# A change to a kernel

A Trainium2 kernel in Tile. Each change is traced through the code before it is run; then its result is given, and at the end why.

## The inputs

From the reference program:

~~~python
D_MODEL = 1024
BATCH = 1
SEQ = 256
DEPTH = 2
F32 = jnp.float32
CTX_LEN = 256
GRID_W = 64
HEAD_DIM = 64
GROUP_WIDTH = D_MODEL // 4
BLOCK = 128
NORM_EPS = 1e-6
ROPE_BASE = 10000.0
SWA_HEADS = GROUP_WIDTH // HEAD_DIM
SWA_KV_HEADS = SWA_HEADS // 2
WINDOW = 128
RET_HEADS = GROUP_WIDTH // HEAD_DIM
RET_CHUNK = 128
DIFF_HEADS = GROUP_WIDTH // HEAD_DIM
DIFF_DIM = HEAD_DIM // 2
LRU_WIDTH = GROUP_WIDTH
LRU_BLOCKS = 4
LRU_BLOCK = LRU_WIDTH // LRU_BLOCKS
CONV_WIDTH = 4
LRU_C = 8.0
D_FF = 2816
N_EXPERTS = 8
TOP_K = 2
D_FF_EXPERT = 3584
PROJ_WIDTHS = (
    SWA_HEADS * HEAD_DIM, SWA_KV_HEADS * HEAD_DIM, SWA_KV_HEADS * HEAD_DIM,
    RET_HEADS * HEAD_DIM, RET_HEADS * HEAD_DIM, RET_HEADS * HEAD_DIM, RET_HEADS * HEAD_DIM,
    DIFF_HEADS * 2 * DIFF_DIM, DIFF_HEADS * 2 * DIFF_DIM, DIFF_HEADS * HEAD_DIM,
    LRU_WIDTH, LRU_WIDTH)
D_IN = sum(PROJ_WIDTHS)
kernel_name = 'hybrid_parallel_heads_dit_block'
~~~

The reference program's inputs, by name, type and shape:

~~~text
x: float32 [1, 256, 1024]
c: float32 [1, 1024]
ctx: float32 [1, 256, 1024]
c_ctx: float32 [1024]
w_ada: float32 [2, 1024, 6144]
b_ada: float32 [2, 6144]
g_norm1: float32 [2, 1024]
g_norm2: float32 [2, 1024]
w_in: float32 [2, 1024, 2816]
w_out: float32 [2, 1024, 1024]
attn_sink: float32 [2, 4]
ret_decay_logit: float32 [2, 2, 4]
ret_gn: float32 [2, 256]
diff_lambda: float32 [2, 4, 32]
diff_gn: float32 [2, 256]
conv_w: float32 [2, 4, 256]
conv_b: float32 [2, 256]
lru_wa: float32 [2, 2, 4, 64, 64]
lru_ba: float32 [2, 2, 256]
lru_wx: float32 [2, 2, 4, 64, 64]
lru_bx: float32 [2, 2, 256]
lru_lambda: float32 [2, 2, 256]
ffn_w1: float32 [1, 1024, 2816]
ffn_w3: float32 [1, 1024, 2816]
ffn_w2: float32 [1, 2816, 1024]
moe_router: float32 [1, 1024, 8]
moe_w1: float32 [1, 8, 1024, 3584]
moe_w3: float32 [1, 8, 1024, 3584]
moe_w2: float32 [1, 8, 3584, 1024]
final_norm: float32 [1024]
~~~

## The kernel

This version passes the check below. Parts that the changes do not touch are left out, as marked.

~~~python
import math
from contextlib import ExitStack
import numpy as np
import concourse.bass as bass
import concourse.tile as tile
from concourse import mybir
F32 = mybir.dt.float32
F32R = mybir.dt.float32r
I32 = mybir.dt.int32
U32 = mybir.dt.uint32
AF = mybir.ActivationFunctionType
ALU = mybir.AluOpType
AX = mybir.AxisListType
PSUM = bass.MemoryType.PSUM
P = 128
D = 1024
KT = D // P
NL = 256
NT = 512
HD = 64
WINDOW = 128
EPS = 1e-6
FF = 2816
NF = FF // P
HF = NF // 2
NE = 8
FE = 3584
NCH = FE // 512
CAPS = ((128,), (128, 64), (128,), (128,), (128,), (64,), (64,), (64,))
BIG = {5: ((0, 2), (1, 5)), 6: ((2, 1), (3, 3), (4, 5)), 7: ((5, 1), (6, 4))}
OVER = tuple(sum(c) for c in CAPS)
NEG = -1e30
GELU_C = math.sqrt(2.0 / math.pi)
_LC = {}
# ... lines 35 to 43 left out
NCST = _off
_TA = {n: i * P for i, n in enumerate(("ident", "ones", "half", "r64", "r32"))}
NTA = P * len(_TA)
_TR = {n: i * P for i, n in enumerate(("iota", "iota64", "fold"))}
NTR = P * len(_TR)
NTS = P + 24
_TM = {"ma": 0, "mb": P, "cosA": 256, "sinA": 512, "cosR": 768, "sinR": 1024, "cosD": 1280, "sinD": 1536}
NTM = 1792
class Net:
    def __init__(self, ctx, tc, I, out):
        self.ctx, self.tc, self.nc, self.I, self.out = ctx, tc, tc.nc, I, out
        nc = self.nc
        self.uid = 0
        self.const = ctx.enter_context(tc.tile_pool(name="const", bufs=1))
        self.cst = self.const.tile([P, NCST], F32, name="cst")
        self.tab = self.const.tile([P, NTA], F32, name="tab")
        self.X = self.const.tile([P, KT, NT], F32, name="X")
        self.mod = [self.const.tile([P, 48, 2], F32, name=f"mod{l}") for l in range(2)]
        self.amp = [[self.const.tile([P, KT, 2], F32, name=f"amp{l}{i}") for i in range(2)] for l in range(2)]
        self.sc = self.const.tile([P, KT, 32], F32, name="sc")
# ... lines 64 to 68 left out
    def load_x(self):
        for h in range(2):
            self.nc.sync.dma_start(self.X[:, 4 * h:4 * h + 4], self.I["xT"][:, 4 * h:4 * h + 4])
    def nm(self, s):
        self.uid += 1
        return f"{s}_{self.uid}"
    def c(self, name, l=0, i=None, n=1):
        o, w = _LC[l, name]
        return self.cst[:, o:o + w] if i is None else self.cst[:, o + i:o + i + n]
    def t(self, name, n=P):
        if name in _TR:
            return self.tabr[:, _TR[name]:_TR[name] + n]
        return self.tab[:, _TA[name]:_TA[name] + n]
    def stile(self, tag, dt, base, i):
        n = self.nr[i]
        self.nr[i] += 1
        more = self.extra[1 + i] if self.extra else 0
        own = n % (base + more) >= base
        pool, bufs, t = (self.extra[0], more, tag + "x") if own else (self.stream, base, tag)
        return pool, dict(tag=t, bufs=bufs)
    def raw(self, src, n=2048):
        pool, kw = self.stile("raw", F32, 3, 0)
        t = pool.tile([P, 2048], F32, name=self.nm("raw"), **kw)
        self.nc.sync.dma_start(t[:, :n], src)
        return t
    def split(self, t, n=2048, step=1024):
        out = []
        for c in range(0, n, step):
            m = min(step, n - c)
            pool, kw = self.stile("w", F32R, 3, 1)
            hi = pool.tile([P, 1024], F32R, name=self.nm("whi"), **{**kw, "tag": kw["tag"] + "hi"})
            lo = pool.tile([P, 1024], F32R, name=self.nm("wlo"), **{**kw, "tag": kw["tag"] + "lo"})
            self.nc.scalar.activation(hi[:, :m], t[:, c:c + m], AF.Copy)
            self.nc.vector.tensor_sub(lo[:, :m], t[:, c:c + m], hi[:, :m].bitcast(F32))
            out.append((hi, lo))
        return out
    def weights(self, src, n=2048, step=1024):
        return self.split(self.raw(src, n), n, step)
    def to_parts(self, hi, lo, src):
        self.nc.scalar.activation(hi, src, AF.Copy)
        self.nc.vector.tensor_sub(lo, src, hi.bitcast(F32))
    def mm3(self, out, lhi, llo, rhi, rlo, first, last):
        mm = self.nc.tensor.matmul
        mm(out, llo, rhi, start=first, stop=False)
        mm(out, lhi, rlo, start=False, stop=False)
        mm(out, lhi, rhi, start=False, stop=last)
    def silu_c(self):
        nc = self.nc
        nc.vector.memset(self.sc, 0.0)
        cc = self.c("c")
        th = self.const.tile([P, 16], F32, name="thc")
        nc.scalar.activation(th, cc, AF.Tanh, scale=0.5)
        nc.vector.scalar_tensor_tensor(th, th, 1.0, cc, ALU.add, ALU.mult)
        nc.vector.tensor_scalar(self.sc[:, :, 0:2], th.rearrange("p (k s) -> p k s", s=2), 0.5, None, ALU.mult)
    def scratch(self, pool, bufs):
        return lambda name: pool.tile([P, 512], F32, tag="t", name=self.nm(name), bufs=bufs)
    def ada(self, l, g, scratch):
        nc = self.nc
        st = {}
        def step(k):
            if k == 0:
                st["ps"] = self.ps.tile([P, 512], F32, tag="ada", name=self.nm("ada"), bufs=1)
            w = self.raw(self.I["ada"][l, g, k])
            for j in range(4):
                nc.tensor.matmul(st["ps"][32 * j:32 * j + 32, :], self.sc[:, k, :], w[:, j * 512:(j + 1) * 512],
                                 start=k == 0, stop=k == KT - 1)
        def last():
            sb = scratch()("adas")
            nc.scalar.activation(sb, st["ps"], AF.Copy)
            pt = self.ps.tile([P, 512], F32, tag="tp", name=self.nm("adat"))
            for j in range(4):
                nc.tensor.transpose(pt[:, j * P:(j + 1) * P], sb[:, j * P:(j + 1) * P], self.t("ident"))
# ... lines 141 to 152 left out
    def tick(self, n=1):
        for _ in range(n):
            if self.bg:
                self.bg.pop(0)()
    def mcol(self, l, i, k, s):
        return self.mod[l][:, i * 8 + k, s:s + 1]
    def rstd(self, n, pool):
        nc = self.nc
        acc = pool("nacc")
        for k in range(KT):
            if k == 0:
                nc.scalar.activation(acc[:, :n], self.X[:, k, :n], AF.Square)
                continue
            sq = pool("nsq")
            nc.scalar.activation(sq[:, :n], self.X[:, k, :n], AF.Square)
            nc.vector.tensor_add(acc[:, :n], acc[:, :n], sq[:, :n])
        return self.inv_rms(acc, n, 1.0 / D, 1, pool)
    def inv_rms(self, sq, n, scale, halves, pool):
        nc = self.nc
# ... lines 172 to 174 left out
        pc = self.ps.tile([P, 512], F32, tag="tp", name=self.nm("nms"))
        for t in range(nt):
            nc.tensor.matmul(pc[:, t * halves:(t + 1) * halves], sq[:, t * P:(t + 1) * P], cols, start=True, stop=True)
        r = self.const.tile([P, 8], F32, tag="rs", name=self.nm("rs"), bufs=2)
        nc.scalar.activation(r[:, :nt * halves], pc[:, :nt * halves], AF.Sqrt, bias=self.c("eps"), scale=scale)
        nc.vector.reciprocal(r[:, :nt * halves], r[:, :nt * halves])
        pr = self.ps.tile([P, 512], F32, tag="tp", name=self.nm("nrb"))
        dg = pool("dg")
        for h in range(halves):
            for t in range(nt):
                i = t * halves + h
                if i % 4 == 0 and i:
                    dg = pool("dg")
                d = dg[:, (i % 4) * P:(i % 4 + 1) * P]
                nc.vector.tensor_scalar(d, self.t("ident"), r[:, i:i + 1], None, ALU.mult)
                nc.tensor.matmul(pr[h * w:(h + 1) * w, t * P:(t + 1) * P], self.t("ones", w), d, start=True, stop=True)
        return pr
    def norm_mod(self, l, i, n, pool, hhi, hlo, y):
        nc = self.nc
        r = self.rstd(n, pool)
        for k in range(KT):
            nc.vector.tensor_mul(y[:, k, :n], self.X[:, k, :n], r[:, :n])
            for s in range(n // NL):
                v = y[:, k, s * NL:(s + 1) * NL]
                a, b = self.amp[l][i][:, k, s:s + 1], self.mcol(l, 3 * i, k, s)
                if hhi is not None:
                    nc.scalar.activation(hhi[:, k, s * NL:(s + 1) * NL], v, AF.Identity, scale=a, bias=b)
                nc.vector.tensor_scalar(v, v, a, b, ALU.mult, ALU.add)
            if hhi is not None:
                nc.vector.tensor_sub(hlo[:, k, :n], y[:, k, :n], hhi[:, k, :n].bitcast(F32))
    def mixers(self, l):
        nc, tc, I = self.nc, self.tc, self.I
        full = l == 0
        nq = NT if full else NL
        with ExitStack() as cx:
            mp = cx.enter_context(tc.tile_pool(name=f"mix{l}", bufs=1))
            hhi = self.hp.tile([P, KT, NT], F32R, tag="hhi", name=f"hhi{l}")
            hlo = self.hp.tile([P, KT, NT], F32R, tag="hlo", name=f"hlo{l}")
            self.tm = mp.tile([P, NTM], F32, name=f"tm{l}")
            bd = mp.tile([P, 8, P], F32, name=f"bd{l}")
            self.mp = mp
            o = mp.tile([P, KT, NT], F32, name=f"o{l}")
# ... lines 217 to 223 left out
            cols = self.small(l)
            if not full:
                self.bg = self.route_start(l)
            def proj(w, i, n):
                hi, lo = w[i]
                ps = self.ps.tile([P, 512], F32, tag="mm", name=self.nm("pp"))
                for k in range(KT):
                    s = slice(k * P, (k + 1) * P)
                    self.mm3(ps[:, :n], hi[:, s], lo[:, s], hhi[:, k, :n], hlo[:, k, :n], k == 0, k == KT - 1)
                return ps
            def pair(j, n):
                w = self.weights(I["win"][l, j])
                self.tick()
                return [proj(w, i, n) for i in range(2)]
            V = mp.tile([P, 4, 640], F32, name=f"V{l}")
            mm = nc.tensor.matmul
            for ch in range(2):
                pv = [self.ps.tile([P, 512], F32, tag=t, name=self.nm("pv")) for t in ("mm", "mm", "sc", "sc")]
                for kh in range(2):
                    for q, (hi, lo) in enumerate(self.weights(I["winv"][l, ch, kh], 1280, 640)):
                        for tt in range(4):
                            ts = slice(tt * P, (tt + 1) * P)
                            for kk in range(2):
                                k = 4 * kh + 2 * q + kk
                                ws = slice(kk * 320, (kk + 1) * 320)
                                mm(pv[tt][:, :320], hhi[:, k, ts], lo[:, ws], start=k == 0, stop=False)
                                mm(pv[tt][:, :320], hhi[:, k, ts], hi[:, ws], start=False, stop=False)
                                mm(pv[tt][:, :320], hlo[:, k, ts], hi[:, ws], start=False, stop=k == KT - 1)
                for tt in range(4):
                    nc.scalar.activation(V[:, tt, ch * 320:(ch + 1) * 320], pv[tt][:, :320], AF.Copy)
            lx = [self.lru_in(l, j, ps) for j, ps in enumerate(pair(0, NT))]
            ly = [self.gelu_in(ps, nq) for ps in pair(1, nq)]
            for j in range(2):
                self.lru(l, j, lx[j], ly[j], bd, cols, o[:, 6 + j, :], full)
            dq = [self.rope(ps, nq, 32 ** -0.5, "D", "r32") for ps in pair(2, nq)]
            dk = [self.rope(ps, NT, 1.0, "D", "r32") for ps in pair(3, NT)]
            self.diff(l, dq, dk, V, cols, o, full)
            rq = [self.rope(ps, nq, 1.0, "R", "r64") for ps in pair(4, nq)]
            rk = [self.rope(ps, NT, HD ** -0.5, "R", "r64") for ps in pair(5, NT)]
            rg = [self.silu_in(ps, nq) for ps in pair(6, nq)]
            self.retention(l, rq, rk, rg, V, cols, o, full)
            aq = [self.rope(ps, nq, HD ** -0.5, "A", "r64") for ps in pair(7, nq)]
            w = self.weights(I["wink"][l], 1024)
            ak = self.rope(proj(w, 0, NT), NT, 1.0, "A", "r64")
            self.swa(l, aq, ak, V, cols, o, full)
            if l == 0:
                self.tick(18)
            ohi = self.hp.tile([P, KT, NT], F32R, tag="hhi", name=f"ohi{l}")
            olo = self.hp.tile([P, KT, NT], F32R, tag="hlo", name=f"olo{l}")
            for k in range(KT):
                self.to_parts(ohi[:, k, :nq], olo[:, k, :nq], o[:, k, :nq])
            for j in range(4):
                w = self.weights(I["wout"][l, j])
                for i in range(2):
                    m = 2 * j + i
                    hi, lo = w[i]
                    ps = self.ps.tile([P, 512], F32, tag="mm", name=self.nm("po"))
                    for k in range(KT):
                        s = slice(k * P, (k + 1) * P)
                        self.mm3(ps[:, :nq], hi[:, s], lo[:, s], ohi[:, k, :nq], olo[:, k, :nq], k == 0, k == KT - 1)
                    self.residual(l, 2, m, ps, nq)
                    if not full:
                        self.route_step(l, m)
            if not full:
                self.route(l)
    def residual(self, l, i, m, ps, n):
        for s in range(n // NL):
            sl = slice(s * NL, (s + 1) * NL)
            self.nc.vector.scalar_tensor_tensor(self.X[:, m, sl], ps[:, sl], self.mcol(l, i, m, s),
                                                self.X[:, m, sl], ALU.mult, ALU.add)
    SLOTS = dict(qk=10, a=8, p=5, pt=3, n=3, hn=2)
    def T(self, name, tag="a"):
        return self.mp.tile([P, 520], F32, tag=tag, name=self.nm(name), bufs=self.SLOTS[tag])[:, :512]
    def S(self, name, n=1, bufs=4):
        return self.mp.tile([P, n], F32, tag=f"s{n}", name=self.nm(name), bufs=bufs)
    def softplus_neg(self, out, z, n):
        nc = self.nc
        w = self.mp.tile([P, 5, n], F32, tag="spn", name=self.nm("spn"), bufs=2)
# ... lines 302 to 305 left out
        nc.scalar.activation(e, e, AF.Exp)
        nc.vector.tensor_scalar(s, e, 2.0, None, ALU.add)
        nc.vector.reciprocal(s, s)
        nc.vector.tensor_mul(s, s, e)
        nc.vector.tensor_mul(s2, s, s)
        nc.vector.tensor_scalar(q, s2, 2.0 / 17, 2.0 / 15, ALU.mult, ALU.add)
        for d in (13, 11, 9, 7, 5, 3, 1):
            nc.vector.tensor_mul(q, q, s2)
            nc.vector.tensor_scalar(q, q, 2.0 / d, None, ALU.add)
        nc.vector.tensor_mul(q, q, s)
        nc.vector.tensor_add(out, q, a)
    def small(self, l):
        nc, mp = self.nc, self.mp
        r = {}
        sp2 = mp.tile([P, 2, 4], F32, name=f"sp2{l}")
# ... lines 321 to 324 left out
        hb = mp.tile([P, 8], F32, name=f"hb{l}")
# ... lines 326 to 328 left out
        lg = mp.tile([P, 4, 8], F32, name=f"lg{l}")
# ... lines 330 to 334 left out
        lam = mp.tile([P, 4], F32, name=f"lam{l}")
        dl2 = mp.tile([P, 2, 32], F32, name=f"dl2{l}")
# ... lines 337 to 341 left out
        self.lam_init = 0.8 - 0.6 * math.exp(-0.3 * l)
        nc.vector.tensor_scalar(lam[:, 2:3], lam[:, 2:3], self.lam_init, None, ALU.add)
        r["lam"] = lam[:, 2:3]
        gn = mp.tile([P, 4], F32, name=f"gn{l}")
# ... lines 346 to 349 left out
    def decay(self, h, lg, dist):
        nc = self.nc
        dpos, dneg, dl = dist
        W = []
        a = self.T("wa")[:, :384]
        nc.vector.tensor_scalar(a, dpos, lg[:, 0, h:h + 1], None, ALU.mult)
        nc.vector.scalar_tensor_tensor(a, dneg, lg[:, 0, 4 + h:5 + h], a, ALU.mult, ALU.add)
        nc.scalar.activation(a, a, AF.Exp)
        nc.vector.scalar_tensor_tensor(a, dl, 0.0, a, ALU.is_equal, ALU.add)
        W.append(a)
        a = self.T("wa")[:, :384]
# ... lines 361 to 366 left out
    def tmv(self, name):
        return self.tm[:, _TM[name]:_TM[name] + NL]
    def rope(self, ps, n, scale, kind, rot):
        nc = self.nc
        q = self.T("rp", "qk")
        nc.scalar.activation(q[:, :n], ps[:, :n], AF.Copy, scale=scale)
        pr = self.ps.tile([P, 512], F32, tag="tp", name=self.nm("rot"))
        nc.tensor.matmul(pr[:, :NL], self.t(rot), q[:, :NL], start=True, stop=True)
        m = self.T("rm", "n")
        nc.vector.tensor_mul(m[:, :NL], pr[:, :NL], self.tmv("sin" + kind))
        nc.vector.tensor_mul(q[:, :NL], q[:, :NL], self.tmv("cos" + kind))
        nc.vector.tensor_add(q[:, :NL], q[:, :NL], m[:, :NL])
        return q
    def silu_in(self, ps, n):
        nc = self.nc
        g = self.T("sg", "qk")
        nc.scalar.activation(g[:, :n], ps[:, :n], AF.Tanh, scale=0.5)
        nc.vector.scalar_tensor_tensor(g[:, :n], g[:, :n], 1.0, ps[:, :n], ALU.add, ALU.mult)
        return g
    def gelu_in(self, ps, n):
        nc = self.nc
        y, z = self.T("gy"), self.T("gz", "n")
        nc.scalar.activation(y[:, :n], ps[:, :n], AF.Copy)
        nc.scalar.activation(z[:, :n], ps[:, :n], AF.Square)
        nc.vector.tensor_scalar(z[:, :n], z[:, :n], 0.044715, 1.0, ALU.mult, ALU.add)
        nc.vector.tensor_mul(z[:, :n], z[:, :n], y[:, :n])
        nc.scalar.activation(z[:, :n], z[:, :n], AF.Tanh, scale=GELU_C)
        nc.vector.scalar_tensor_tensor(y[:, :n], z[:, :n], 1.0, y[:, :n], ALU.add, ALU.mult)
        return y
    def lru_in(self, l, j, ps):
        nc = self.nc
        xp = self.mp.tile([P, 520], F32, tag="a", name=self.nm("xp"), bufs=self.SLOTS["a"])
# ... lines 399 to 404 left out
        w = self.c("convw", l)
        nc.vector.tensor_scalar(uv, xp[:, :, 0:256], w[:, 4 * j:4 * j + 1], self.c("convb", l, j), ALU.mult, ALU.add)
        for t in range(1, 4):
            nc.vector.scalar_tensor_tensor(uv, xp[:, :, t:t + 256], w[:, 4 * j + t:4 * j + t + 1], uv, ALU.mult, ALU.add)
        return u
    def lru(self, l, j, u, gl, bd, cols, o, full):
# ... lines 411 to 413 left out
        for d in range(2):
            th = []
            for g in range(2):
                ps = self.ps.tile([P, 512], F32, tag="mm", name=self.nm("gate"))
# ... lines 418 to 445 left out
    def head_rstd(self, y, n):
        nc = self.nc
        sq = self.T("hq", "hn")
        nc.scalar.activation(sq[:, :n], y[:, :n], AF.Square)
        return self.inv_rms(sq, n, 1.0 / HD, 2, lambda name: self.T(name, "n"))
    def transpose_p(self, p, nk):
        nc = self.nc
        pt = self.ps.tile([P, 512], F32, tag="tp", name=self.nm("ptp"))
        for i in range(nk):
            nc.tensor.transpose(pt[:, i * P:(i + 1) * P], p[:, i * P:(i + 1) * P], self.t("ident"))
        t = self.T("pt", "pt")
        nc.scalar.activation(t[:, :nk * P], pt[:, :nk * P], AF.Copy)
        return t
    def blocks(self, full):
        return [(0, 0, 4), (P, 0, 4)] + ([(2 * P, NL, 2), (3 * P, NL, 2)] if full else [])
    def pv(self, po, h, q0, k0, nk, pt, V, vcol):
        r = (h % 2) * HD
        for i in range(nk):
            self.nc.tensor.matmul(po[r:r + HD, q0:q0 + P], V[:, k0 // P + i, vcol:vcol + HD],
                                  pt[:, i * P:(i + 1) * P], start=i == 0, stop=i == nk - 1)
    def diff(self, l, q, k, V, cols, o, full):
        nc = self.nc
        n = NT if full else NL
        for j in range(2):
            po = self.ps.tile([P, 512], F32, tag="acc", name=self.nm("do"), bufs=1)
            for h in (2 * j, 2 * j + 1):
                for q0, k0, nk in self.blocks(full):
# ... lines 473 to 475 left out
                    for m in range(2):
                        r = (h % 2) * HD + 32 * m
                        ps = self.ps.tile([P, 512], F32, tag="sc", name=self.nm("ds"))
# ... lines 479 to 498 left out
    def swa(self, l, q, k, V, cols, o, full):
# ... lines 500 to 502 left out
        for j in range(2):
            po = self.ps.tile([P, 512], F32, tag="acc", name=self.nm("ao"), bufs=1)
            for h in (2 * j, 2 * j + 1):
                g = h // 2
                r = g * HD
                for bi, (q0, k0, nk) in enumerate(self.blocks(full)):
                    w = nk * P
                    ps = self.ps.tile([P, 512], F32, tag="sc", name=self.nm("as"))
# ... lines 511 to 528 left out
    def retention(self, l, q, k, g, V, cols, o, full):
# ... lines 530 to 536 left out
        for j in range(2):
            po = self.ps.tile([P, 512], F32, tag="acc", name=self.nm("ro"), bufs=1)
            for h in (2 * j, 2 * j + 1):
                r = (h % 2) * HD
                W = self.decay(h, cols["lg"], dist)
                for qs, keys in [(0, ((0, 0), (1, 0), (2, 1), (3, 1)))] + ([(NL, ((2, 0), (3, 0)))] if full else []):
                    for i, (kt, tb) in enumerate(keys):
                        if i % 2 == 0:
                            ps = self.ps.tile([P, 512], F32, tag="sc", name=self.nm("rs"))
# ... lines 546 to 551 left out
                        nc.tensor.matmul(po[r:r + HD, qs:qs + NL], V[:, kt, P + HD * h:P + HD * h + HD],
                                         sw[:, c:c + NL], start=i == 0, stop=i == len(keys) - 1)
            y = self.T("ry", "hn")
            nc.scalar.activation(y[:, :n], po[:, :n], AF.Copy)
            rs = self.head_rstd(y, n)
            nc.vector.tensor_mul(y[:, :n], y[:, :n], rs[:, :n])
            nc.vector.scalar_tensor_tensor(o[:, 2 + j, :n], y[:, :n], cols["gn"][:, j:j + 1], g[j][:, :n],
                                           ALU.mult, ALU.mult)
    def ffn(self, l):
        nc, I = self.nc, self.I
        with self.tc.tile_pool(name="ffn", bufs=1) as fp:
            hhi = self.hp.tile([P, KT, NT], F32R, tag="hhi", name="fhhi")
            hlo = self.hp.tile([P, KT, NT], F32R, tag="hlo", name="fhlo")
            self.extra = (fp, 2, 2)
            y = fp.tile([P, HF, NT], F32, tag="uhi", name="fy")
# ... lines 567 to 569 left out
            for hf in range(2):
                uhi = fp.tile([P, HF, NT], F32R, tag="uhi", name=f"uhi{hf}")
                ulo = fp.tile([P, HF, NT], F32R, tag="ulo", name=f"ulo{hf}")
                f = 0
                while f < HF:
                    nf = 2 if f == 0 else 1
                    w = [self.weights(I["ffn13"][hf * HF + f + i]) for i in range(nf)]
                    pss = [[self.ps.tile([P, 512], F32, tag=t, name=self.nm("pf")) for t in ("mm", "sc")] for _ in range(nf)]
                    todo = [(i, q, k) for i in range(nf) for q in range(2) for k in range(KT)]
                    if nf > 1 and hf == 0:
                        todo.sort(key=lambda x: x[2])
                    for i, q, k in todo:
# ... lines 582 to 584 left out
                    for i in range(nf):
                        u = fp.tile([P, NT], F32, tag="u", name=self.nm("u"), bufs=2)
# ... lines 587 to 591 left out
                for m in range(KT):
                    w = self.weights(I["ffn2"][hf, m], HF * P)
                    ps = self.ps.tile([P, 512], F32, tag=("mm", "sc")[m % 2], name=self.nm("pf2"))
# ... lines 595 to 600 left out
    def route_start(self, l):
        nc, rp = self.nc, self.rp
        st = self.rt = {}
        mk = st["mk"] = lambda name, shape, dt=F32: rp.tile(shape, dt, name=name)
        st["tab"] = mk("tabs", [P, NTS])
        st["rw"] = mk("rw", [P, KT, NE])
        nc.sync.dma_start(st["tab"], self.I["tabs"])
        nc.sync.dma_start(st["rw"], self.I["router"])
        bias = mk("rbias", [P, NE])
        def step(half):
            sh = self.T("sh", "n")
# ... lines 612 to 614 left out
            pt = self.ps.tile([P, 512], F32, tag="ada", name=self.nm("sht"), bufs=1)
            for i in range(4):
                nc.tensor.transpose(pt[:, i * P:(i + 1) * P], sh[:, i * P:(i + 1) * P], self.t("ident"))
            for tt in range(2):
                nc.scalar.activation(self.X[:, 4 * half:4 * half + 4, NL + tt * P:NL + (tt + 1) * P],
                                     pt.rearrange("p (k c) -> p k c", k=4), AF.Copy)
            pb = self.ps.tile([P, 512], F32, tag="ada", name=self.nm("shr"), bufs=1)
            for i in range(4):
# ... lines 623 to 629 left out
    def route_step(self, l, m):
        nc, st = self.nc, self.rt
        x = self.X[:, m, :NL]
        if m == 0:
            st["lg"] = [self.ps.tile([P, 512], F32, tag="tp", name=self.nm("lgt")) for _ in range(2)]
            st["zt"] = [self.ps.tile([P, 512], F32, tag=t, name=self.nm("zt"), bufs=n)
                        for t, n in (("sc", 2), ("sc", 2), ("acc", 1), ("ada", 1))]
            st["acc"] = self.T("racc", "hn")
        z = self.T("z")[:, :NL]
        nc.scalar.activation(z, x, AF.Copy, scale=self.amp[l][1][:, m, 0:1])
        sq = st["acc"] if m == 0 else self.T("rsq", "n")
        nc.scalar.activation(sq[:, :NL], x, AF.Square)
        if m == 0:
            nc.scalar.activation(self.S("rd"), sq[:, :1], AF.Sqrt)
        else:
            nc.vector.tensor_add(st["acc"][:, :NL], st["acc"][:, :NL], sq[:, :NL])
        for tt in range(2):
            zz = z[:, tt * P:(tt + 1) * P]
            nc.tensor.matmul(st["lg"][tt][:, :NE], zz, st["rw"][:, m], start=m == 0, stop=m == KT - 1)
            nc.tensor.transpose(st["zt"][2 * tt + m // 4][:, m % 4 * P:(m % 4 + 1) * P], zz, self.t("ident"))
    def route(self, l):
        nc, st = self.nc, self.rt
        mk = st["mk"]
        tab = st["tab"]
        upper, io8, low, over = tab[:, :P], tab[:, P:P + 8], tab[:, P + 8:P + 16], tab[:, P + 16:P + 24]
        ps = self.ps.tile([P, 512], F32, tag="mm", name=self.nm("rss"))
        for tt in range(2):
            nc.tensor.matmul(ps[:, tt:tt + 1], st["acc"][:, tt * P:(tt + 1) * P], self.t("ones", 1), start=True, stop=True)
        rs = mk("rrs", [P, 2])
        nc.scalar.activation(rs, ps[:, :2], AF.Sqrt, bias=self.c("eps"), scale=1.0 / D)
        nc.vector.reciprocal(rs, rs)
        M = mk("M", [P, 2, NE])
        gate = mk("gate", [P, 2, NE])
        T2 = range(2)
        lg, mx, fx, w, oh = ([mk(f"{n}{tt}", sh) for tt in T2] for n, sh in (
            ("lgt", [P, NE]), ("mx", [P, 8]), ("fx", [P, 8]), ("w", [P, 4]), ("oh", [P, 2, NE])))
        ix = [mk(f"ix{tt}", [P, 8], U32) for tt in T2]
        for tt in T2:
            nc.vector.scalar_tensor_tensor(lg[tt], st["lg"][tt][:, :NE], rs[:, tt:tt + 1], st["bias"], ALU.mult, ALU.add)
            nc.vector.max(mx[tt], lg[tt])
            nc.vector.max_index(ix[tt], mx[tt], lg[tt])
            nc.vector.tensor_copy(fx[tt], ix[tt])
            for i in range(2):
                nc.vector.tensor_scalar(oh[tt][:, i], io8, fx[tt][:, i:i + 1], None, ALU.is_equal)
            nc.vector.tensor_add(M[:, tt], oh[tt][:, 0], oh[tt][:, 1])
        ps = self.ps.tile([P, 512], F32, tag="mm", name="cnt")
        nc.tensor.matmul(ps[:, 0:8], upper, M[:, 0], start=True, stop=True)
        nc.tensor.matmul(ps[:, 8:16], upper, M[:, 1], start=True, stop=False)
        nc.tensor.matmul(ps[:, 8:16], self.t("ones"), M[:, 0], start=False, stop=True)
        nc.tensor.matmul(ps[:, 16:24], self.t("ones"), M[:, 0], start=True, stop=False)
        nc.tensor.matmul(ps[:, 16:24], self.t("ones"), M[:, 1], start=False, stop=True)
        pos = mk("pos", [P, 3, NE])
        nc.scalar.activation(pos.rearrange("p a e -> p (a e)"), ps[:, 0:24], AF.Copy)
        pm = mk("pm", [P, 2, NE])
        nc.vector.tensor_scalar(pm, M, -4096.0, 4096.0, ALU.mult, ALU.add)
        nc.vector.tensor_add(pm, pm, pos[:, :2])
        for tt in T2:
            for half in range(2):
                xs = self.X[:, 4 * half:4 * half + 4, NL + tt * P:NL + (tt + 1) * P]
                zt = st["zt"][2 * tt + half].rearrange("p (k c) -> p k c", k=4)
                nc.vector.scalar_tensor_tensor(xs, zt, rs[:, tt:tt + 1], xs, ALU.mult, ALU.add)
        for tt in T2:
            nc.vector.tensor_sub(w[tt][:, 0:1], mx[tt][:, 1:2], mx[tt][:, 0:1])
            nc.scalar.activation(w[tt][:, 1:2], w[tt][:, 0:1], AF.Exp)
            nc.vector.tensor_scalar(w[tt][:, 2:3], w[tt][:, 1:2], 1.0, None, ALU.add)
            nc.vector.reciprocal(w[tt][:, 2:3], w[tt][:, 2:3])
            nc.vector.tensor_mul(w[tt][:, 3:4], w[tt][:, 1:2], w[tt][:, 2:3])
            nc.vector.tensor_scalar(oh[tt][:, 0], oh[tt][:, 0], w[tt][:, 2:3], None, ALU.mult)
            nc.vector.scalar_tensor_tensor(gate[:, tt], oh[tt][:, 1], w[tt][:, 3:4], oh[tt][:, 0], ALU.mult, ALU.add)
        key, cmp, rank = mk("key", [P, NE]), mk("cmp", [P, NE, NE]), mk("rank", [P, NE])
        nc.vector.tensor_scalar(key, low, 1e-3, None, ALU.mult)
        nc.vector.tensor_add(key, key, pos[:, 2])
        kf = key.unsqueeze(1).to_broadcast([P, NE, NE])
        ke = key.unsqueeze(2).to_broadcast([P, NE, NE])
        nc.vector.tensor_tensor(cmp, kf, ke, ALU.is_gt)
        nc.vector.reduce_sum(rank, cmp, AX.X)
        perm = mk("perm", [P, NE, NE])
        nc.vector.tensor_tensor(perm, rank.unsqueeze(1).to_broadcast([P, NE, NE]),
                                io8.unsqueeze(2).to_broadcast([P, NE, NE]), ALU.is_equal)
        def by_slot(name, v):
            tmp = mk(name + "_t", [P, NE, NE])
            nc.vector.tensor_mul(tmp, perm, v.unsqueeze(1).to_broadcast([P, NE, NE]))
            r = mk(name, [P, NE])
            nc.vector.reduce_sum(r, tmp, AX.X)
            return r
        order = by_slot("order", io8)
        count = by_slot("count", pos[:, 2])
        self.oi, self.ci = mk("oi", [P, NE], I32), mk("ci", [P, NE + 1], I32)
        nc.vector.tensor_copy(self.oi, order)
        more = mk("more", [P, NE + 1])
        nc.vector.tensor_sub(more[:, :NE], count, over)
        nc.vector.tensor_scalar(more[:, :NE], more[:, :NE], 0.0, None, ALU.max)
        nc.vector.reduce_sum(more[:, NE:], more[:, :NE], AX.X)
        nc.vector.tensor_copy(self.ci, more)
        sp, sg = ([by_slot(f"{n}{tt}", v[:, tt]) for tt in T2] for n, v in (("sp", pm), ("sg", gate)))
        self.spos = [[pm[:, tt, 0:1] if q == 0 else sp[tt][:, q:q + 1] for q in range(NE)] for tt in T2]
        self.sgate = [[gate[:, tt, 0:1] if q == 0 else sg[tt][:, q:q + 1] for q in range(NE)] for tt in T2]
    def gather(self, s, base, width):
        nc, mo, aux = self.nc, self.mo, self.aux
        big = "b" if s == 1 else ""
        G = mo.tile([P, 2, P], F32, tag="G", name=self.nm("G"), bufs=2)
        GT = mo.tile([P, NL], F32R, tag="GT" + big, name=self.nm("GT"), bufs=2)
        sp = mo.tile([P, 4], F32, tag="sp" + big, name=self.nm("spb"), bufs=2)
        for tt in range(2):
            nc.vector.tensor_scalar(sp[:, tt:tt + 1], self.spos[tt][s], float(-base), None, ALU.add)
            nc.vector.tensor_scalar(G[:, tt], self.t("iota" if width == P else "iota64"), sp[:, tt:tt + 1], None,
                                    ALU.is_equal)
        pt = aux.tile([P, 512], F32, tag="x", name=self.nm("gt"))
        for tt in range(2):
            nc.tensor.transpose(pt[:, tt * P:(tt + 1) * P], G[:, tt], self.t("ident"))
        for tt in range(2):
            nc.tensor.matmul(pt[:, NL:NL + 1], G[:, tt], self.sgate[tt][s], start=tt == 0, stop=tt == 1)
        nc.vector.tensor_copy(GT, pt[:, :NL])
        nc.vector.tensor_copy(sp[:, 2:3], pt[:, NL:NL + 1])
        xs = [mo.tile([P, KT, P], F32R, tag=f"x{i}{big}{width if big else ''}", name=self.nm("xg"), bufs=1 if big else 2)
              for i in range(2 if width == P else 1)]
        nk = 512 // width
        for part in range(KT // nk):
            px = aux.tile([P, 512], F32, tag="x", name=self.nm("px"))
            for k in range(nk):
                kk = part * nk + k
                for tt in range(2):
                    nc.tensor.matmul(px[:, k * width:(k + 1) * width], self.X[:, kk, NL + tt * P:NL + (tt + 1) * P],
                                     G[:, tt, :width], start=tt == 0, stop=tt == 1)
            v = px.rearrange("p (k c) -> p k c", k=nk)
            sl = slice(part * nk, (part + 1) * nk)
            if width == P:
                self.to_parts(xs[0][:, sl], xs[1][:, sl], v)
            else:
                self.to_parts(xs[0][:, sl, :64], xs[0][:, sl, 64:], v)
        return xs, GT, sp[:, 2:3]
    def combine(self, l, n, y, GT, gc, last=False):
        nc, mo = self.nc, self.mo
        yg = mo.tile([P, 512], F32, tag="yg", name=self.nm("yg"), bufs=2)
        yh = mo.tile([P, 512], F32R, tag="yh", name=self.nm("yh"), bufs=2)
        yl = mo.tile([P, 512], F32R, tag="yl", name=self.nm("yl"), bufs=2)
        nc.scalar.activation(yg, y, AF.Copy, scale=gc)
        self.to_parts(yh, yl, yg)
        for m2 in range(2):
            pool, tag = (self.hpp, "h") if last else (self.aux, "x")
            pc = pool.tile([P, 512], F32, tag=tag, name=self.nm("pc"))
            for i in range(2):
                m = 2 * m2 + i
                ms = slice(m * P, (m + 1) * P)
                nc.tensor.matmul(pc[:, i * NL:(i + 1) * NL], yl[:, ms], GT, start=True, stop=False)
                nc.tensor.matmul(pc[:, i * NL:(i + 1) * NL], yh[:, ms], GT, start=False, stop=True)
            for i in range(2):
                self.residual(l, 5, 4 * n + 2 * m2 + i, pc[:, i * NL:(i + 1) * NL], NL)
    def up(self, expert, j, wi, kh, blocks, pss):
        mm = self.nc.tensor.matmul
        if kh == 0:
            pss += [self.hpp.tile([P, 512], F32, tag="h", name=self.nm("ph")) for _ in blocks]
        for q, (hi, lo) in enumerate(self.weights(self.I["moe"][expert, j, 2 * wi + kh])):
            for ps, (xs, *_) in zip(pss, blocks):
                for kk in range(2):
                    k = 4 * kh + 2 * q + kk
                    ws = slice(kk * 512, (kk + 1) * 512)
                    end = k == KT - 1
                    mm(ps, xs[0][:, k], lo[:, ws], start=k == 0, stop=False)
                    mm(ps, xs[0][:, k], hi[:, ws], start=False, stop=end and len(xs) == 1)
                    if len(xs) > 1:
                        mm(ps, xs[1][:, k], hi[:, ws], start=False, stop=end)
    def hidden(self, acts):
        nc, mo = self.nc, self.mo
        parts = []
        for a in acts:
            pt = self.hpp.tile([P, 512], F32, tag="h", name=self.nm("ht"))
            hh = mo.tile([P, 4, P], F32R, tag="hh", name=self.nm("hh"), bufs=3)
            if len(a) == 1:
                for i in range(4):
                    nc.tensor.transpose(pt[:, i * P:(i + 1) * P], a[0][:, i * P:(i + 1) * P], self.t("ident"))
                hl = mo.tile([P, 4, P], F32R, tag="hl", name=self.nm("hl"), bufs=2)
                self.to_parts(hh, hl, pt.rearrange("p (f c) -> p f c", f=4))
                parts.append((hh, hl))
            else:
                for q in range(2):
                    for i in range(4):
                        nc.tensor.matmul(pt[:, q * 256 + i * 64:q * 256 + (i + 1) * 64], a[q][:, i * P:(i + 1) * P],
                                         self.t("fold", 64), start=True, stop=True)
                m = mo.tile([P, 256], F32, tag="nm", name=self.nm("nm"), bufs=2)
                nc.scalar.activation(m, pt[:, :256], AF.Silu)
                nc.vector.tensor_mul(m, m, pt[:, 256:])
                self.to_parts(hh[:, :, :64], hh[:, :, 64:], m.rearrange("p (f c) -> p f c", f=4))
                parts.append((hh,))
        return parts
    def down(self, expert, j, n, parts, y, first, last):
        mm = self.nc.tensor.matmul
        ws = self.weights(self.I["moe"][expert, j, 4 + n])
        for b, hs in enumerate(parts):
            yn = y(b)
            for f in range(4):
                hi, lo = ws[f // 2]
                c = slice(f % 2 * 512, (f % 2 + 1) * 512)
                st, sp = first and f == 0, last and f == 3
                mm(yn, hs[0][:, f], lo[:, c], start=st, stop=False)
                mm(yn, hs[0][:, f], hi[:, c], start=False, stop=sp and len(hs) == 1)
                if len(hs) > 1:
                    mm(yn, hs[1][:, f], hi[:, c], start=False, stop=sp)
    def ytile(self):
        return self.yp.tile([P, 512], F32, tag="y", name=self.nm("y"))
    def slots(self, l, steps, order, caps, base=0):
        nc, mo = self.nc, self.mo
        state, todo = {}, None
        def start(s):
            if s not in order:
                order[s] = nc.values_load(self.oi[0:1, s:s + 1], engines=[mybir.EngineType.SP], min_val=0, max_val=NE - 1)
            if s not in state:
                state[s] = dict(blocks=[self.gather(s, base + b * P, w) for b, w in enumerate(caps[s])])
        def finish(todo, n):
            s, j, parts = todo
            st = state[s]
            if len(st["blocks"]) == 1:
                if j == n == 0:
                    st["y"] = [self.ytile() for _ in range(2)]
                self.down(order[s], j, n, parts, lambda b: st["y"][n], j == 0, j == NCH - 1)
                if j == NCH - 1:
                    self.combine(l, n, st["y"][n], *st["blocks"][0][1:], last=s == steps[-1][0])
                return
            ys = []
            def temp(b):
                ys.append(self.ytile())
                return ys[b]
            if j == n == 0:
                st["acc"] = [mo.tile([P, D], F32, tag="yacc", name=self.nm("yacc"), bufs=2) for _ in parts]
            self.down(order[s], j, n, parts, temp, True, True)
            for acc, y, b in zip(st["acc"], ys, st["blocks"]):
                c = acc[:, n * 512:(n + 1) * 512]
                if j == 0:
                    nc.vector.tensor_copy(c, y)
                else:
                    nc.vector.tensor_add(c, c, y)
                if j == NCH - 1:
                    self.combine(l, n, c, *b[1:])
        for i, (s, j) in enumerate(steps):
            start(s)
            blocks = state[s]["blocks"]
            acts = []
            if todo:
                todo = (*todo[:2], self.hidden(todo[2]))
            pss = []
            for kh in range(2):
                self.up(order[s], j, 0, kh, blocks, pss)
            for ps, b in zip(pss, blocks):
                a = mo.tile([P, 512], F32, tag="act", name=self.nm("act"), bufs=5)
                nc.scalar.activation(a, ps, AF.Silu if len(b[0]) > 1 else AF.Copy)
                acts.append([a])
            pss = []
            self.up(order[s], j, 1, 0, blocks, pss)
            if todo:
                finish(todo, 0)
            self.up(order[s], j, 1, 1, blocks, pss)
            for a, ps, b in zip(acts, pss, blocks):
                if len(b[0]) > 1:
                    nc.vector.tensor_mul(a[0], a[0], ps)
                else:
                    a.append(mo.tile([P, 512], F32, tag="act", name=self.nm("act"), bufs=5))
# ... lines 886 to 888 left out
            todo = (s, j, acts)
            if i + 3 < len(steps):
                start(steps[i + 3][0])
        todo = (*todo[:2], self.hidden(todo[2]))
        for n in range(2):
            finish(todo, n)
    def experts(self, cx, l):
        nc, tc = self.nc, self.tc
        pool = lambda name, bufs, **kw: cx.enter_context(tc.tile_pool(name=name, bufs=bufs, **kw))
        mo = self.mo = pool("moe", 1, reuse_waits="tile")
        self.extra = (mo, 3, 3)
        self.tabr = mo.tile([P, NTR], F32, name="tabr2")
        nc.sync.dma_start(self.tabr, self.I["tabr"])
        self.yp = pool("yp", 4, space=PSUM)
        self.hpp = pool("hpp", 3, space=PSUM)
        self.aux = pool("aux", 1, space=PSUM)
        order = {0: 0}
        steps = []
        for s in (0, 5, 2, 6, 3, 7, 4):
            mine = [(s, j) for j in range(NCH)]
            for i, at in BIG.get(s, ()):
                mine.insert(mine.index((s, at)), (1, i))
            steps += mine
        self.slots(l, steps, order, CAPS)
# ... lines 913 to 922 left out
    def finish(self):
        nc, mo = self.nc, self.mo
        pc = [self.ytile() for _ in range(2)]
        r = self.const.tile([P, 8], F32, tag="rs", name=self.nm("rs"), bufs=2)
        for k in range(0, KT, 2):
            sq = mo.tile([P, 512], F32, tag="act", name=self.nm("fq"), bufs=5)
            nc.scalar.activation(sq.rearrange("p (k n) -> p k n", k=2), self.X[:, k:k + 2, :NL], AF.Square)
            if k == 0:
                nc.scalar.activation(r[:, 4:5], sq[:, :1], AF.Sqrt)
            for i in range(2):
                for t in range(2):
                    o = i * NL + t * P
                    nc.tensor.matmul(pc[t][:, :1], sq[:, o:o + P], self.t("ones", 1), start=k + i == 0,
                                     stop=k + i == KT - 1)
        for t in range(2):
            nc.scalar.activation(r[:, t:t + 1], pc[t][:, :1], AF.Sqrt, bias=self.c("eps"), scale=1.0 / D)
        nc.vector.reciprocal(r[:, :2], r[:, :2])
        dg = mo.tile([P, 512], F32, tag="act", name=self.nm("fd"), bufs=5)
        pr = self.hpp.tile([P, 512], F32, tag="h", name=self.nm("fr"))
        for t in range(2):
            d = dg[:, t * P:(t + 1) * P]
            nc.vector.tensor_scalar(d, self.t("ident"), r[:, t:t + 1], None, ALU.mult)
            nc.tensor.matmul(pr[:, t * P:(t + 1) * P], self.t("ones"), d, start=True, stop=True)
        for k in range(0, KT, 2):
            o = mo.tile([P, 2, NL], F32, tag="act", name=self.nm("fo"), bufs=5)
            for i in range(2):
                nc.vector.scalar_tensor_tensor(o[:, i], self.X[:, k + i, :NL], self.c("final", 0, k + i), pr[:, :NL],
                                               ALU.mult, ALU.mult)
            nc.sync.dma_start(self.out[:, k:k + 2], o)
def backbone(ctx, tc, I, out, stop=None, dump=None):
    net = Net(ctx, tc, I, out)
    net.rp = ctx.enter_context(tc.tile_pool(name="route", bufs=1))
    net.stream = ctx.enter_context(tc.tile_pool(name="stream", bufs=2))
    with ExitStack() as a:
        pool = lambda name, bufs, **kw: a.enter_context(tc.tile_pool(name=name, bufs=bufs, **kw))
# ... lines 958 to 976 left out
def _feat(v, n):
    return np.ascontiguousarray(np.asarray(v).reshape(n, P).T)
def _constants():
    f = np.float32
    i = np.arange(P)
    tab = np.zeros((P, NTA), f)
# ... lines 983 to 1005 left out
    def put(name, ang, rep):
        tm[:, _TM["cos" + name]:][:, :NL] = np.tile(np.cos(ang).astype(f).T, (rep, 1))
        tm[:, _TM["sin" + name]:][:, :NL] = np.tile(np.sin(ang).astype(f).T, (rep, 1))
    def axial(dim):
        row = np.repeat(np.arange(NL // 64, dtype=f), 64)
        col = np.tile(np.arange(64, dtype=f), NL // 64)
        n = dim // 4
        inv = (f(10000.0) ** (-np.arange(n, dtype=f) / f(n))).astype(f)
        return np.concatenate([row[:, None] * inv, col[:, None] * inv], axis=-1)
# ... lines 1015 to 1029 left out
    def put(l, name, v):
        o, w = _LC[l, name]
        cst[:, o:o + w] = v
# ... lines 1033 to 1088 left out
def kernel(**inputs):
# ... lines 1090 to 1092 left out
    arrays, I = {}, {}
    for name, v in layout(inputs).items():
        arrays[f"in_{name}"] = v
        I[name] = nc.dram_tensor(f"in_{name}", v.shape, mybir.dt.from_np(v.dtype), kind="ExternalInput").ap()
    out = nc.dram_tensor("out_0", (P, KT, NL), F32, kind="ExternalOutput").ap()
# ... lines 1098 to 1103 left out
~~~

## The check

Each version is built for the chip and then run in the instruction-level simulator with its race detector on. The run must end, and the outputs must be finite and agree with the reference within bounds. A version can fail by a data race, a semaphore race, a deadlock, NaN or inf, wrong values, a read of memory that it has not written, or a refusal by the build. The simulator fills memory that was never written with NaN and refuses most reads of bytes that still belong to an earlier tile. Tile gives a tile its slot at its first write; tiles of one tag take their slots in the order in which the code first writes them, while other ready work may be reordered; a deadlock over slots is found when the kernel is built.

## Change 1, to the kernel above

~~~diff
--- before.py
+++ after.py
@@ -281,10 +281,11 @@
                     for k in range(KT):
                         s = slice(k * P, (k + 1) * P)
                         self.mm3(ps[:, :nq], hi[:, s], lo[:, s], ohi[:, k, :nq], olo[:, k, :nq], k == 0, k == KT - 1)
+                    if not full and m:
+                        self.route_step(l, m - 1)
                     self.residual(l, 2, m, ps, nq)
-                    if not full:
-                        self.route_step(l, m)
             if not full:
+                self.route_step(l, KT - 1)
                 self.route(l)
     def residual(self, l, i, m, ps, n):
         for s in range(n // NL):
@@ -651,7 +652,7 @@
         nc, st = self.nc, self.rt
         mk = st["mk"]
         tab = st["tab"]
-        upper, io8, low, over = tab[:, :P], tab[:, P:P + 8], tab[:, P + 8:P + 16], tab[:, P + 16:P + 24]
+        upper, io8 = tab[:, :P], tab[:, P:P + 8]
         ps = self.ps.tile([P, 512], F32, tag="mm", name=self.nm("rss"))
         for tt in range(2):
             nc.tensor.matmul(ps[:, tt:tt + 1], st["acc"][:, tt * P:(tt + 1) * P], self.t("ones", 1), start=True, stop=True)
@@ -683,11 +684,13 @@
         pm = mk("pm", [P, 2, NE])
         nc.vector.tensor_scalar(pm, M, -4096.0, 4096.0, ALU.mult, ALU.add)
         nc.vector.tensor_add(pm, pm, pos[:, :2])
+        late = mk("late", [P, 2])
         for tt in T2:
+            nc.vector.scalar_tensor_tensor(late[:, tt:tt + 1], M[:, tt, 0:1], 0.0, rs[:, tt:tt + 1], ALU.mult, ALU.add)
             for half in range(2):
                 xs = self.X[:, 4 * half:4 * half + 4, NL + tt * P:NL + (tt + 1) * P]
                 zt = st["zt"][2 * tt + half].rearrange("p (k c) -> p k c", k=4)
-                nc.vector.scalar_tensor_tensor(xs, zt, rs[:, tt:tt + 1], xs, ALU.mult, ALU.add)
+                nc.vector.scalar_tensor_tensor(xs, zt, late[:, tt:tt + 1], xs, ALU.mult, ALU.add)
         for tt in T2:
             nc.vector.tensor_sub(w[tt][:, 0:1], mx[tt][:, 1:2], mx[tt][:, 0:1])
             nc.scalar.activation(w[tt][:, 1:2], w[tt][:, 0:1], AF.Exp)
@@ -696,6 +699,13 @@
             nc.vector.tensor_mul(w[tt][:, 3:4], w[tt][:, 1:2], w[tt][:, 2:3])
             nc.vector.tensor_scalar(oh[tt][:, 0], oh[tt][:, 0], w[tt][:, 2:3], None, ALU.mult)
             nc.vector.scalar_tensor_tensor(gate[:, tt], oh[tt][:, 1], w[tt][:, 3:4], oh[tt][:, 0], ALU.mult, ALU.add)
+        st["lists"] = M, pos, pm, gate
+        self.spos, self.sgate = ([[v[:, tt, 0:1]] for tt in T2] for v in (pm, gate))
+    def rank(self):
+        nc, st = self.nc, self.rt
+        mk, tab = st["mk"], st["tab"]
+        io8, low, over = tab[:, P:P + 8], tab[:, P + 8:P + 16], tab[:, P + 16:P + 24]
+        M, pos, pm, gate = st["lists"]
         key, cmp, rank = mk("key", [P, NE]), mk("cmp", [P, NE, NE]), mk("rank", [P, NE])
         nc.vector.tensor_scalar(key, low, 1e-3, None, ALU.mult)
         nc.vector.tensor_add(key, key, pos[:, 2])
@@ -721,10 +731,11 @@
         nc.vector.tensor_scalar(more[:, :NE], more[:, :NE], 0.0, None, ALU.max)
         nc.vector.reduce_sum(more[:, NE:], more[:, :NE], AX.X)
         nc.vector.tensor_copy(self.ci, more)
-        sp, sg = ([by_slot(f"{n}{tt}", v[:, tt]) for tt in T2] for n, v in (("sp", pm), ("sg", gate)))
-        self.spos = [[pm[:, tt, 0:1] if q == 0 else sp[tt][:, q:q + 1] for q in range(NE)] for tt in T2]
-        self.sgate = [[gate[:, tt, 0:1] if q == 0 else sg[tt][:, q:q + 1] for q in range(NE)] for tt in T2]
-    def gather(self, s, base, width):
+        for n, v, at in (("sp", pm, self.spos), ("sg", gate, self.sgate)):
+            for tt in range(2):
+                r = by_slot(f"{n}{tt}", v[:, tt])
+                at[tt] += [r[:, q:q + 1] for q in range(1, NE)]
+    def gather(self, s, base, width, first=False):
         nc, mo, aux = self.nc, self.mo, self.aux
         big = "b" if s == 1 else ""
         G = mo.tile([P, 2, P], F32, tag="G", name=self.nm("G"), bufs=2)
@@ -734,18 +745,12 @@
             nc.vector.tensor_scalar(sp[:, tt:tt + 1], self.spos[tt][s], float(-base), None, ALU.add)
             nc.vector.tensor_scalar(G[:, tt], self.t("iota" if width == P else "iota64"), sp[:, tt:tt + 1], None,
                                     ALU.is_equal)
-        pt = aux.tile([P, 512], F32, tag="x", name=self.nm("gt"))
-        for tt in range(2):
-            nc.tensor.transpose(pt[:, tt * P:(tt + 1) * P], G[:, tt], self.t("ident"))
-        for tt in range(2):
-            nc.tensor.matmul(pt[:, NL:NL + 1], G[:, tt], self.sgate[tt][s], start=tt == 0, stop=tt == 1)
-        nc.vector.tensor_copy(GT, pt[:, :NL])
-        nc.vector.tensor_copy(sp[:, 2:3], pt[:, NL:NL + 1])
         xs = [mo.tile([P, KT, P], F32R, tag=f"x{i}{big}{width if big else ''}", name=self.nm("xg"), bufs=1 if big else 2)
               for i in range(2 if width == P else 1)]
         nk = 512 // width
         for part in range(KT // nk):
-            px = aux.tile([P, 512], F32, tag="x", name=self.nm("px"))
+            pool, tag = (aux, "x") if part == 0 or not first else (self.hpp, "h")
+            px = pool.tile([P, 512], F32, tag=tag, name=self.nm("px"))
             for k in range(nk):
                 kk = part * nk + k
                 for tt in range(2):
@@ -757,6 +762,13 @@
                 self.to_parts(xs[0][:, sl], xs[1][:, sl], v)
             else:
                 self.to_parts(xs[0][:, sl, :64], xs[0][:, sl, 64:], v)
+        pt = aux.tile([P, 512], F32, tag="x", name=self.nm("gt"))
+        for tt in range(2):
+            nc.tensor.transpose(pt[:, tt * P:(tt + 1) * P], G[:, tt], self.t("ident"))
+        for tt in range(2):
+            nc.tensor.matmul(pt[:, NL:NL + 1], G[:, tt], self.sgate[tt][s], start=tt == 0, stop=tt == 1)
+        nc.vector.tensor_copy(GT, pt[:, :NL])
+        nc.vector.tensor_copy(sp[:, 2:3], pt[:, NL:NL + 1])
         return xs, GT, sp[:, 2:3]
     def combine(self, l, n, y, GT, gc, last=False):
         nc, mo = self.nc, self.mo
@@ -831,10 +843,12 @@
         nc, mo = self.nc, self.mo
         state, todo = {}, None
         def start(s):
+            if len(state) == 1 and not base:
+                self.rank()
             if s not in order:
                 order[s] = nc.values_load(self.oi[0:1, s:s + 1], engines=[mybir.EngineType.SP], min_val=0, max_val=NE - 1)
             if s not in state:
-                state[s] = dict(blocks=[self.gather(s, base + b * P, w) for b, w in enumerate(caps[s])])
+                state[s] = dict(blocks=[self.gather(s, base + b * P, w, not state and not base) for b, w in enumerate(caps[s])])
         def finish(todo, n):
             s, j, parts = todo
             st = state[s]
~~~

### Trace

1. Hunks in order.
 - mixers: `route_step` moves one m later and ahead of `residual`; touches X[:, m-1], PSUM tags tp/sc/acc/ada, and T tags.
 - route: `low, over` leave. A new rp tile `late` [P,2] becomes the scalar of the X update.
 - route is split: `st["lists"]` is stored, and `spos`/`sgate` start with one entry per tt. The rest becomes method `rank`.
 - rank appends entries 1..7 with `at[tt] +=`.
 - gather: the transpose/gate block moves to the end. A `first` flag sends parts after 0 to pool hpp, tag h.
 - slots.start: calls `self.rank()` when `len(state) == 1 and not base`.

2. Does the delayed `route_step` read the right X? The trips for l=1 are as follows. m=0: `if not full and m` is false, then residual writes X[:,0]. m=1: matmuls, `route_step(l, 0)` reads X[:,0,:NL], then residual writes X[:,1]. m=4: step 3, then residual 4. m=7: step 6, then residual 7. After the loop, `route_step(l, KT - 1)` handles 7, then `route`. All eight run once and in order, each after its own residual. The start flag falls at m==0 and the stop flag at m==7. Each `zt` tile is written by four transposes at columns m%4*P, as before. Closed by `self.route_step(l, KT - 1)`.

3. Does the extra live `ps` starve tag mm? The step uses tp, sc, acc and ada, never mm, and `ps` is read by residual right afterwards. No cycle arises there.

4. Is `late` right? It is M[:,tt,0:1] * 0.0 + rs[:,tt:tt+1], and M is a sum of 0/1 one-hots, so it is finite. The result equals rs. Operands are [P,1] SBUF fp32, and the scalar pointer is `rs[:, tt:tt+1]`. The next Vector instruction reads `late`; Tile tracks that dependency and puts in the wait the Trainium skill's page "VectorE: DVE Perf Modes" calls for on a same-engine read-after-write. Values are unchanged.

5. Names moved into `rank`: io8, low, over, M, pos, pm and gate come from `tab` and `st["lists"]`. The local `rank` tile does not touch the method. Every one has a writer in `route`.

6. gather for slot 0: `self.spos[tt][0]` is pm[:,tt,0:1] and `self.sgate[tt][0]` is gate[:,tt,0:1], both set in route. Width 128 gives nk=4 and parts 0 and 1: part 0 in aux "x", part 1 in hpp "h". Then pt takes aux "x" once part 0 has been evacuated by `to_parts`. The h tile is evacuated by `to_parts` as well, so both slots come free. In pt, the matmul at column 256 with start at tt==0 clears the bank's bits, but the transposed columns keep their data and nothing accumulates onto them. G has two slots and is held a little longer. `not state` is evaluated before the assignment stores the entry, so it is true for slot 0 only. This part holds.

7. How often does `rank` run? `experts` builds steps from s=0 first. `BIG.get(0, ())` is empty, so steps[0..6] are (0,0)..(0,6) and steps[7] is (5,0). Calls of `start`:
 - i=0 head: start(0), state empty, no rank, slot 0 gathered.
 - i=0 tail: start(steps[3][0]) = start(0). len(state) is 1, base is 0, so rank runs (first).
 - i=1 head: start(0), len still 1, rank runs (second). i=1 tail: third.
 - i=2: fourth and fifth. i=3: sixth and seventh.
 - i=4 head: eighth. i=4 tail: start(steps[7][0]) = start(5), ninth; then gather(5) makes len(state) 2.
 The guard tests a state that stays at 1 until slot 5 is gathered, and nothing printed records that rank already ran. Lines 886-888 are left out of the loop but cannot lie inside `start`, which the diff prints whole.

8. What do nine runs do to the lists? `at[tt] += [...]` appends 7 entries each time, so spos[tt] has 1+63=64 entries. Indices 1..7 name the tiles of the first run; values alone would be right. The question becomes which slots those tiles hold.

9. Which slot do repeats take? `mk` is `rp.tile(shape, dt, name=name)` with pool "route", bufs=1 and no tag. If all calls through this lambda shared one tag, M, gate, rs and tab would already be fighting for one slot while all live, so the tag must follow the name. A second `mk("sp0", ...)` therefore shares the single slot of the first. It may be written only once the first sp0 is released, that is after all accessors of the first.

10. Who accesses the first sp0? Among others, `self.spos[tt][s]` in gather for s = 5, 1, 2, 6, 3, 7, 4, all indexing the first run's entries. So the second sp0's `reduce_sum` waits for the last of those gathers, although it stands before them in the code. Could reordering rescue it by running the gathers early?

11. Follow the dependence. Second sp0 cannot be written, so second `sp0_t` is not released. Third `sp0_t` cannot be written, so third `perm`, read by it, is not released, and fourth `perm` has no slot. `order` of the fourth run needs fourth perm, and each later run needs the earlier ones' slots, so the ninth `oi` is never written. `order[5] = nc.values_load(self.oi[0:1, 5:6], ...)` reads the ninth `oi`, since `self.oi` is rebound each run. Weights of slot 5 are loaded from `I["moe"][expert, ...]` with that register.

12. Can the gathers all complete without slot 5's weights? Tags x0 and x1 have bufs=2: slot 0 and slot 5 fill them, slot 2 takes slot 0's after its `up`, and slot 6 needs slot 5's tile. That is released only after `up(order[5], ...)`, which needs the register. So gather(6) waits on oi (ninth), oi waits on sp0 (second), and sp0 waits on gather(6). The cycle is closed whatever order the scheduler chooses.

13. Other possible outcomes: a builder that rejects a repeated name would refuse the kernel instead, but no printed check says so and the loop-tile sharing rule allows repeats. Wrong values would need distinct slots for repeats, which bufs=1 does not give.

14. Weighing: the routing delay, `late` and the moved gather block all hold. The certain fault is the repeated `self.rank()`, whose first-run sp/sg tiles stay live past the later runs wanting the same single slots. The forecast is a deadlock over slots, found when the kernel is built.

Verdict before the run: it deadlocks (chance of passing: 5 in 100).

### Result

The version deadlocked.

~~~text
DeadlockException: Deadlock detected!
Tile sp0_7534 (needed by I-7535, InstTensorReduce from kernel.py::723) is waiting for a slot of tag 'sp0' (without tag= or offset=, a tile's tag is its name) of pool 'route' (bufs=1); all of that tag's slots are held by sp0_7493.
Tile sp1_7538 (needed by I-7539, InstTensorReduce from kernel.py::723) is waiting for a slot of tag 'sp1' (without tag= or offset=, a tile's tag is its name) of pool 'route' (bufs=1); all of that tag's slots are held by sp1_7497.
Tile sg0_7542 (needed by I-7543, InstTensorReduce from kernel.py::723) is waiting for a slot of tag 'sg0' (without tag= or offset=, a tile's tag is its name) of pool 'route' (bufs=1); all of that tag's slots are held by sg0_7501.
Tile sg1_7546 (needed by I-7547, InstTensorReduce from kernel.py::723) is waiting for a slot of tag 'sg1' (without tag= or offset=, a tile's tag is its name) of pool 'route' (bufs=1); all of that tag's slots are held by sg1_7505.
Tile sp0_t_7721 (needed by I-7722, InstTensorTensor from kernel.py::721) is waiting for a slot of tag 'sp0_t' (without tag= or offset=, a tile's tag is its name) of pool 'route' (bufs=1); all of that tag's slots are held by sp0_t_7532.
Tile sp1_t_7725 (needed by I-7726, InstTensorTensor from kernel.py::721) is waiting for a slot of tag 'sp1_t' (without tag= or offset=, a tile's tag is its name) of pool 'route' (bufs=1); all of that tag's slots are held by sp1_t_7536.
Tile sg0_t_7729 (needed by I-7730, InstTensorTensor from kernel.py::721) is waiting for a slot of tag 'sg0_t' (without tag= or offset=, a tile's tag is its name) of pool 'route' (bufs=1); all of that tag's slots are held by sg0_t_7540.
Tile sg1_t_7733 (needed by I-7734, InstTensorTensor from kernel.py::721) is waiting for a slot of tag 'sg1_t' (without tag= or offset=, a tile's tag is its name) of pool 'route' (bufs=1); all of that tag's slots are held by sg1_t_7544.
[cut]
~~~

## Trying a fix

Trace steps 7 and 10 to 12 found it: the second `rank` needs sp0_7534 while sp0_7493 still feeds later gathers. sp1, sg0, sg1 and the `_t` tiles (lines 723, 721) repeat it; the message is cut. `start` must call `rank` once, before a new second slot.

~~~diff
--- before.py
+++ after.py
@@ -844,5 +844,5 @@
         state, todo = {}, None
         def start(s):
-            if len(state) == 1 and not base:
+            if s not in state and len(state) == 1 and not base:
                 self.rank()
             if s not in order:
~~~

The repeated `start(0)` calls no longer match. Only `start(5)` at the tail of i=4 runs `rank`, and its gather makes `len(state)` 2. Each name is then made once, and the lists reach 8 entries before slot 5 reads `self.oi` and `spos`. No tile or slot is added. The remaining risk is a fault in the delayed `route_step`, the moved gather block or left-out lines that the deadlock hid; the printed order supports all of them. Chance of passing: 90 in 100.

The patched version passed the check.

The pass confirms the cause and shows that no second fault failed the check; the patched version was not run on a chip. The patch cures the fault. It gives up the early place of `rank`, now at the tail of index 4 instead of index 0; one call at the tail of index 0 would keep it, which was not tried. "the `_t` tiles (lines 723, 721) repeat it" is false: no gather reads them. They wait because the second run's unwritten `sp` and `sg` tiles keep their inputs held.

## Why change 1 failed

A tile from `mk` is tagged by its name and has one slot in pool `route` (`bufs=1`). A name made again waits until all accessors of the earlier tile are done, so no accessor of the earlier tile may depend on the later one. Here the gather for slot 6 needed slot 5's `x0` tile and through it the last `oi`, which waited in turn on the second run's tiles. Before change 1 this code stood in `route`, which is called once, and each name was made once.

On a chip. The build stops while the instructions are being ordered, so no program exists and nothing reaches a chip.

The trace in hindsight. The forecast was right, and for the true cause. Step 7 decided it by counting the calls of `start`; its nine runs recount correctly, as do the 64 entries of step 8. The message confirms the tag-by-name reading of step 9 and the first links of steps 10 and 11, and removes step 13's doubt about repeated names.

Step 4 calls `rs[:, tt:tt+1]` the scalar pointer of the `late` instruction. The scalar there is the constant 0.0, and `rs[:, tt:tt+1]` is the second tensor input; the value is as the step says. Step 5 says that every name has a writer in `route`, but `io8`, `low` and `over` are views of `tab`, which a DMA in `route_start` fills.

Step 12 has one false detail: "Tags x0 and x1 have bufs=2: slot 0 and slot 5 fill them". `CAPS[5]` is `(64,)`, so slot 5 takes only `x0`; `x1` keeps a free slot. The cycle still closes through `x0`. No step needed a left-out line for the finding. No second fault was named, and the patched version showed none.

To carry over. When code that ran once moves behind a guard inside a function called every step, count the calls for which the guard holds. Then check whether any later accessor of its `bufs=1` tiles, tagged by name, depends on what a further run writes; an accessor that does not only delays that run.
